# A change to a kernel

A Trainium2 kernel in raw Bass. Each change is traced through the code before it is run; then its result is given, and at the end why.

## The inputs

From the reference program:

~~~python
D_MODEL = 1024
BATCH = 1
SEQ = 256
DEPTH = 2
DEC_BATCH = 8
DEC_SEQ = 4
PAST_LEN = 2048
PAGE_SIZE = 128
D_MIX = D_MODEL
GROUP_W = D_MIX // 4
H_A = 4
HD_A = GROUP_W // H_A
CONV_W = 4
LRU_C = 8.0
H_B = 4
DK_B = GROUP_W // H_B
DV_B = GROUP_W // H_B
H_C = 4
DK_C = GROUP_W // H_C
DV_C = GROUP_W // H_C
H_D = 4
DK_D = GROUP_W // H_D
DV_D = GROUP_W // H_D
CHUNK = 64
ROPE_BASE = 10000.0
D_FF = 2816
N_EXPERTS = 8
TOP_K = 2
D_FF_EXPERT = 1408
N_DENSE = (DEPTH + 1) // 2
N_MOE = DEPTH // 2
ALPHA = (2.0 * DEPTH) ** 0.25
BETA = (8.0 * DEPTH) ** -0.25
LN_EPS = 1e-5
HEAD_EPS = 1e-6
NEG_BIG = -1e30
LB_FLOOR = 1e-30
PROJ_SIZES = (GROUP_W, GROUP_W,
              H_B * DK_B, H_B * DK_B, H_B * DV_B, H_B * DV_B, H_B, H_B,
              H_C * DK_C, H_C * DK_C, H_C * DV_C, H_C * DV_C,
              H_D * DK_D, H_D * DK_D, H_D * DV_D, H_D * DV_D)
D_IN = sum(PROJ_SIZES)
kernel_name = 'hybrid_rglru_mlstm_retnet_hgrn2_decode_step'
~~~

The reference program's inputs, by name, type and shape:

~~~text
x_prompt: float32 [1, 256, 1024]
x_sample: float32 [8, 4, 1024]
state_rglru_h: float32 [2, 8, 256]
state_rglru_conv: float32 [2, 8, 3, 256]
state_mlstm_C: float32 [2, 8, 4, 64, 64]
state_mlstm_n: float32 [2, 8, 4, 64]
state_mlstm_m: float32 [2, 8, 4]
state_ret_S: float32 [2, 8, 4, 64, 64]
state_hgrn_S: float32 [2, 8, 4, 64, 64]
w_in: float32 [2, 1024, 3592]
w_out: float32 [2, 1024, 1024]
ln_mix_g: float32 [2, 1024]
ln_mix_b: float32 [2, 1024]
ln_ffn_g: float32 [2, 1024]
ln_ffn_b: float32 [2, 1024]
conv_w: float32 [2, 4, 256]
conv_b: float32 [2, 256]
lru_wr: float32 [2, 4, 64, 64]
lru_br: float32 [2, 256]
lru_wi: float32 [2, 4, 64, 64]
lru_bi: float32 [2, 256]
lru_lambda: float32 [2, 256]
mlstm_bi: float32 [2, 4]
mlstm_bf: float32 [2, 4]
mlstm_norm_g: float32 [2, 256]
ret_norm_g: float32 [2, 256]
hgrn_lb: float32 [2, 256]
hgrn_norm_g: float32 [2, 256]
ffn_w1: float32 [1, 1024, 2816]
ffn_w3: float32 [1, 1024, 2816]
ffn_w2: float32 [1, 2816, 1024]
moe_router: float32 [1, 1024, 8]
moe_router_b: float32 [1, 8]
moe_w1: float32 [1, 8, 1024, 1408]
moe_w3: float32 [1, 8, 1024, 1408]
moe_w2: float32 [1, 8, 1408, 1024]
~~~

## The kernel

This version passes the check below. Parts that the changes do not touch are left out, as marked.

~~~python
from contextlib import ExitStack
import numpy as np
import concourse.bass as bass
from concourse import mybir
F32 = mybir.dt.float32
U32 = mybir.dt.uint32
ALU = mybir.AluOpType
ACT = mybir.ActivationFunctionType
AX_X = mybir.AxisListType.X
P = 128
D, KT = 1024, 8
SEQ, NB, DSEQ = 256, 8, 4
NS = NB * DSEQ
T = SEQ + NS
DEPTH, GW, NH, HD = 2, 256, 4, 64
# ... lines 16 to 18 left out
NPT = 28
XA, GA, QB, KB, VB, OB, QC, KC, VC, GC, QD, FD, ID, GD = range(0, NPT, 2)
# ... lines 21 to 27 left out
WS = SEQ + P + NS
LEVELS = (64, 32, 16, 8, 4, 2, 1)
NEG = -1e30
# ... lines 31 to 38 left out
SEVEN_GROUPS = ((0, 2), (2, 5), (5, 7))
CAP, NG, GT = 96, 3, 32
HALVES = slice(0, P), slice(P, T)
TH = T // 2
# ... lines 43 to 45 left out
NUP, KH, KD = 11, KT // 2, 11
HALF_OUT, HALF_DOWN = 6, 5
NCH = 4
CH, CO = D_FE // NCH, D // NCH
FT = D_FE // P
SLOT_AT = (((6, 0), (7, 0), (6, T)), ((6, P), (7, P), (7, T)), ((6, SEQ), (7, SEQ), (6, T + P)))
# ... lines 52 to 65 left out
for _name, _n in (("vectors", NVEC), ("state_cols", 160), ("gate_bias", 2 * DEPTH), ("m0", DEPTH * NB),
                  ("router", KT * HR), ("router_bias", NE)):
    COLS[_name] = (sum(n for _, n in COLS.values()), _n)
# ... lines 69 to 75 stand in the diff
x_sum ln_mean_ps ln_sq ln_fold ln_var_ps ln_xc ln_sd ln_xn z_xc dve_chain
y_stored lgp_ps lgp_done logits_ps first_xe xtk_ps xtk_done flag_ready lg_ready xg_zeroed small_zeroed sel_done pos_ps count_ps places_done oh_ready oh_ps
# ... lines 78 to 81 left out
STEPS = {
    "gate_ps": "gates gif mcol mb",
    "gate_dv": "gsb lif abs rows mcol",
    "gate_ac": "exp ln rows mb",
    "lru_ps": "gates",
    "lru_dv": "conv decay om out gelu",
    "lru_ac": "tanh decay sqrt",
    "hg_ps": "L0 L1 L2 L3 L4 L5 L6 L7 L7s vt keys c0 c1 out states var rb",
# ... lines 90 to 96 stand in the diff
    "ml_dv": "qs w01 w23 keys y pstate states ctr vs rr n",
    "ml_ac": "e01 e23 vt sq sd",
    "th_ac": "ga2 ga GD GC OB",
    "mixed": "A D C B",
# ... lines 101 to 115 left out
def shape_tables():
    parts, where, at = [], {}, 0
    def put(name, a):
        nonlocal at
        a = np.asarray(a, np.float32)
        full = np.zeros((P,) + a.shape[1:], np.float32)
        full[:a.shape[0]] = a
        flat = full.reshape(P, -1)
        where[name] = (at, a.shape[0], a.shape[1:])
        parts.append(flat)
        at += flat.shape[1]
    r = np.arange(P)
    put("ident", np.eye(P))
    put("iota8", np.ones((P, 1)) * np.arange(NE)[None])
    put("groupsum", (r[:, None] % HR == np.arange(NE)[None]))
    put("slot0", np.ones((P, 1)) * (CAP * np.arange(NE))[None])
    put("ones", np.ones((P, P)))
    put("lnmean", np.full((P, P), 1.0 / D))
# ... lines 134 to 140 stand in the diff
    rows = r % HD % half
    put("cos", np.cos(ang.astype(np.float64))[rows])
    put("sin", np.sin(ang.astype(np.float64))[rows] * np.where(r % HD < half, -1.0, 1.0)[:, None])
    j = r[:, None]
    i_seq = np.arange(SEQ)[None]
# ... lines 146 to 152 stand in the diff
    w = np.zeros((P, 3, NH))
    w[:, 0] = np.exp(lg[None] * (SEQ - 1 - j))
    w[:, 1] = np.exp(lg[None] * (P - 1 - j))
    w[:, 2] = np.exp(lg[None] * (DSEQ - 1 - j % DSEQ))
    put("retkeyw", w * HD ** -0.5)
# ... lines 158 to 175 left out
def decoder_kernel(nc, A, out, tab, where):
    with ExitStack() as ctx:
        def sb(name, shape):
            return ctx.enter_context(nc.sbuf_tensor(name, shape, F32))
        S = {n: ctx.enter_context(nc.semaphore(n)) for n in SEMAPHORES}
# ... lines 181 to 190 left out
        def ev(tile, l):
            panel = ORDER.index(tile - tile % 2)
            if panel in SEVEN:
                return seven_out(l, SEVEN.index(panel), 1)
            return S["in_ev"], N_IN * l + dense(2 * panel + tile % 2) + 1
# ... lines 196 to 213 left out
        UP = sb("up_slots", [P, 11, 2048])
        OV = sb("overlay", [P, 11264])
        TB = sb("tables", [P, tab.shape[1]])
# ... lines 217 to 223 stand in the diff
        SM = sb("small", [P, 600])
        LC = sb("layer_consts", [P, 16])
        PS = ctx.enter_context(nc.psum_tensor("ps", [P, 8, 512], F32))
        def tb(name):
            at, rows, shape = where[name]
            n = int(np.prod(shape))
            a = TB[0:rows, at:at + n]
            if len(shape) == 2:
                a = a.rearrange("p (a b) -> p a b", a=shape[0])
            return a
        def cut(buf, at, *shape):
            a = buf[:, at:at + int(np.prod(shape))]
            if len(shape) == 2:
                a = a.rearrange("p (a b) -> p a b", a=shape[0])
            if len(shape) == 3:
                a = a.rearrange("p (a b c) -> p a b c", a=shape[0], b=shape[1])
            if len(shape) == 4:
                a = a.rearrange("p (a b c d) -> p a b c d", a=shape[0], b=shape[1], c=shape[2])
            return a
# ... lines 243 to 246 left out
        ident = tb("ident")
        onesc = tb("ones")
        proj = cut(OV, 0, NPT, T)
        mixed = cut(OV, NPT * T, KT, T)
        ROWS = OV[:, (NPT + KT) * T:11264]
        hid = cut(OV, 0, 22, T)
        SQS = [cut(OV, at * T, KT, T) for at in (0, NPT, 0)]
        XS, RSTD, SDEV = (cut(OV, at * T, 1, T)[:, 0] for at in (25, 26, 27))
        scr = UP[:, 6:11, :].rearrange("p a b -> p (a b)")
        XB = [cut(scr, 4410 + 576 * i, 2, T) for i in range(2)]
# ... lines 257 to 266 stand in the diff
        UPW = UPF[:, 0:16 * D_FE].rearrange("p (s n) -> p s n", n=D_FE)
        W1_PAIR = [UPW[:, W1_AT[k]:W1_AT[k] + 2] for k in range(0, KT, 2)]
# ... lines 269 to 296 left out
        UPSUM = [[cut(UPF, 8 * 2048 + 3072 * h + 1024 * i, 2, KH, P) for i in range(3)] for h in range(2)]
        UPB = [UP[:, s:s + 2, :].rearrange("p j (k n) -> p j k n", n=256) for s, _ in UP_SLOTS]
# ... lines 299 to 305 stand in the diff
        DNSUM = cut(UPF, 8 * 2048 - 192 - 3 * KD * P, 3, KD, P)
        WD = [cut(UPF, 2048 * s[0], 2 * KD, 256) for s in DOWN_SLOTS]
        TX = cut(UPF, 7680, 4, KH, TH)
        BLOCKS = [[cut(UPF, at + 512 * j, KH, P) for j in range(7)] for at in SEVEN_AT]
        SEVEN_OUT = [cut(UPF, at, n, TH) for at, n in ((6 * 2048 + 9530, 2), (3584, 3), (6 * 2048 + 9818, 2))]
# ... lines 311 to 313 left out
        PFIN = sb("prompt_states", [P, 3, 2, HD])
        QH = sb("sample_queries", [P, 2, 2, NS])
        GE = sb("end_decay", [P, 2, 1 + NB])
        SC0 = sb("chunk_state", [P, 2, HD])
        N0S = sb("tmp_small", [P, 64])
        rli, rlf, rtmp = ROWS[:, 0:T], ROWS[:, T:2 * T], ROWS[:, 2 * T:3 * T]
        risc = ROWS[:, 3 * T:3 * T + NS]
        rb, rm = SM[:, 0:T], SM[:, T:2 * T]
# ... lines 322 to 328 stand in the diff
        QN, IS = proj[:, GD, 0:2 * NS].rearrange("p (w t) -> p w t", w=2), sb("inter_scale", [P, 2, NS])[:, :, :]
        k_hg, q_hg, b_hg = proj[:, FD:FD + 2], mixed[:, 6:8], proj[:, GA:GA + 2]
        ATALL = mixed[:, 2:6].rearrange("p k t -> p (k t)")
        AT = ATALL[:, 0:2 * NH * P].rearrange("p (c h i) -> p c h i", c=2, h=NH)
        ATs = ATALL[0:NS, 2 * NH * P:2 * NH * P + NH * NS].rearrange("p (h i) -> p h i", h=NH)
# ... lines 334 to 352 left out
        YG = nc.dram_tensor("expert_rows", (NE * CAP, D), F32, kind="Internal").ap()
        block = ctx.enter_context(nc.Block())
# ... lines 355 to 357 left out
            return b[:, :, :, 0], b[:, :, :, 1]
        def right(x, e):
# ... lines 360 to 365 stand in the diff
        def _(sp):
            def x_half_in(i):
                k = slice(4 * i, 4 * i + 4)
# ... lines 369 to 377 left out
            for l in range(DEPTH):
# ... lines 379 to 383 left out
                if l:
                    sp.wait_ge(S["up_ps"], 11)
# ... lines 386 to 392 left out
                for i in range(4):
                    if i >= 2:
                        sp.wait_ge(S["in_ps"], N_IN * l + 2 * i - 2)
# ... lines 396 to 407 left out
                    if i == 2:
                        if l:
                            sp.wait_ge(S["down_ps"], 3)
                        seven_in(0)
                sp.wait_ge(S["in_ps"], N_IN * l + 8)
                seven_in(1)
                sp.wait_ge(*seven_group("sx_pe", l, 0, 2))
                seven_in(2)
                sp.wait_ge(*seven_group("sx_pe", l, 1, 2))
                seven_in(3)
                sp.wait_ge(*seven_group("sx_pe", l, 2, 2))
                dense_in(8)
                sp.wait_ge(*seven_group("sx_pe", l, 3, 2))
                seven_in(4)
                sp.wait_ge(*mark("ml_ps", "states", l))
                refill(5, ("out", l, 3), w_out[l][3])
                sp.wait_ge(S["in_ps"], N_IN * l + dense(2 * 8 + 1) + 1)
                seven_in(5)
                sp.wait_ge(*seven_group("sx_pe", l, 4, 2))
                seven_in(6)
                sp.wait_ge(*seven_group("sx_pe", l, 5, 2))
                seven_in(7)
                sp.wait_ge(*seven_group("sx_pe", l, 6, 2))
                dense_in(13)
                sp.wait_ge(*seven_group("sx_pe", l, 7, 2))
# ... lines 433 to 435 left out
                if l == 0:
                    refill(1, ("up", 0, 1), f_w3[0][0])
                    sp.wait_ge(S["in_ps"], N_IN)
                    refill(0, ("up", 0, 0), f_w1[0][0])
                if l == 0:
                    for n in range(1, NUP):
                        if n == 1:
                            sp.wait_ge(*mark("mixed", "B", 0))
                        elif n == 2:
                            sp.wait_ge(S["out_ps"], 2)
                        elif n > 2:
                            sp.wait_ge(S["up_ps"], n - 2 if n < 8 else n - 1)
                        for j, (s, w) in enumerate(zip(UP_SLOTS[n], (f_w1, f_w3))):
                            refill(s, ("up", n, j), w[0][n])
                        if n == 7:
                            sp.wait_ge(S["up_ps"], 6)
                            down_in(0)
                    sp.wait_ge(S["up_ps"], NUP)
                    down_in(1)
                    for m in range(2, 4):
                        sp.wait_ge(S["down_ps"], m - 1)
                        down_in(m)
            w1, w3, w2 = (A[n][0] for n in ("moe_w1", "moe_w3", "moe_w2"))
            def up_weights(pairs, sems, w, e, step):
                rows = w[e].rearrange("(p k) n -> p k n", k=KT)
                for i in range(KT // 2):
                    sp.wait_ge(step, KT * (e - 1) + 2 * i + 2)
                    sp.dma_start(pairs[i], rows[:, 2 * i:2 * i + 2, :]).then_inc(sems[i], 16)
            def last_down_weights():
                rows = w2[NE - 1].rearrange("(p i) d -> p i d", i=FT)
# ... lines 466 to 468 left out
                sp.dma_start(wide[:, 0:3], rows[:, 0:3, :]).then_inc(w2_last[0], 16)
                sp.wait_ge(S["u1_step"], KT * NE - 1)
                sp.dma_start(wide[:, 3:6], rows[:, 3:6, :]).then_inc(w2_last[1], 16)
                sp.wait_ge(S["u1_step"], KT * NE)
                sp.dma_start(wide[:, 6:8], rows[:, 6:8, :]).then_inc(w2_last[2], 16)
                sp.dma_start(pair, rows[:, 9:FT, :]).then_inc(w2_last[3], 16)
                sp.wait_ge(S["dn_step"], FT * (NE - 1))
                sp.dma_start(W2ALL[:, 7:8, :], rows[:, 8:9, :]).then_inc(w2_last[2], 16)
            def down_weights(e):
                rows = w2[e].rearrange("(p i) d -> p i d", i=FT)
                for j, (i, end) in enumerate(W2_PARTS):
                    sp.wait_ge(S["dn_step"], FT * (e - 1) + end)
                    sp.dma_start(W2ALL[:, i:end, :], rows[:, i:end, :]).then_inc(w2_full[j], 16)
            def first_pair(pairs, sems, w, i):
                rows = w[0].rearrange("(p k) n -> p k n", k=KT)
                sp.dma_start(pairs[i], rows[:, 2 * i:2 * i + 2, :]).then_inc(sems[i], 16)
# ... lines 485 to 487 left out
            sp.wait_ge(S["in_ps"], 2 * N_IN)
            first_pair(W1_PAIR, w1_full, w1, 0)
            sp.wait_ge(*mark("mixed", "B", 1))
            for i in range(1, 4):
                first_pair(W1_PAIR, w1_full, w1, i)
            sp.wait_ge(S["out_ps"], HALF_OUT + 1)
            first_pair(W3_PAIR, w3_full, w3, 0)
            sp.wait_ge(S["out_ps"], HALF_OUT + 2)
            first_pair(W3_PAIR, w3_full, w3, 1)
            first_down_part(1)
            sp.wait_ge(S["out_ps"], HALF_OUT + 5)
            first_pair(W3_PAIR, w3_full, w3, 2)
            sp.wait_ge(S["out_ps"], HALF_OUT + 6)
            first_pair(W3_PAIR, w3_full, w3, 3)
            first_down_part(3)
            sp.wait_ge(S["x_ready"], 6 * KT)
# ... lines 504 to 526 left out
        def _(pool):
# ... lines 528 to 544 left out
            for l in range(DEPTH):
# ... lines 546 to 550 left out
                if l:
                    pool.wait_ge(S["states_stored"], 16 * STORES * l)
                for kind in range(3):
                    pool.dma_start(S0[:, kind], A["states"][l, kind]).then_inc(S["s0_in"], 16)
                if l:
                    pool.wait_ge(S["out_ps"], 1)
                    for n in range(2):
                        for i in range(4):
# ... lines 559 to 566 stand in the diff
                values(VM_ML, 0)
                if l == 0:
                    for e in range(NE):
                        pool.dma_start(XG[CAP * e:CAP * e + CAP, :], tab[0:CAP, 0:D]).then_inc(S["xg_zeroed"], 16)
                pool.wait_ge(*mark("lru_dv", "out", l))
                pool.wait_ge(*mark("hg_ac", "vt", l))
                values(VM_HG, 2)
                pool.wait_ge(*mark("ret_ac", "vt", l))
                pool.wait_ge(*mark("ml_dv", "rr", l))
                values(VM_RET, 1)
                def store(dst, src, **kw):
                    pool.dma_start(dst, src, **kw).then_inc(S["states_stored"], 16)
# ... lines 579 to 581 left out
                pool.wait_ge(*mark("ml_dv", "states", l))
                store_states(0)
                store(out["mlstm_m"][l], M1[0:P:HR, :])
                pool.wait_ge(*mark("hg_dv", "states", l))
# ... lines 586 to 588 left out
                pool.wait_ge(*mark("ret_dv", "states", l))
# ... lines 590 to 612 left out
            for i, name in enumerate(("ln_ffn_g", "ln_ffn_b")):
                pool.dma_start(LNROWS[:, i], A[name][1:2, :].to_broadcast([P, D])).then_inc(S["ln_rows_in"], 16)
# ... lines 615 to 626 left out
            pool.wait_ge(S["states_stored"], 16 * DEPTH * STORES)
        @block.tensor
        def _(pe):
            def mm(o, lhsT, rhs, start=True, stop=True):
                return pe.matmul(o, lhsT, rhs, start=start, stop=stop)
# ... lines 632 to 636 left out
            def mean(q, h, evicted, count):
# ... lines 638 to 644 left out
                mm(PS[:, 6, c], tb("lnmean"), X[:, 7, c], False, True).then_inc(S["ln_mean_ps"], 1)
# ... lines 646 to 658 left out
            def x_half(q, h, k):
                pe.wait_ge(S["x_ready"], 2 * KT * q + KT * h + k + 1)
            def mix(l):
                A_, B_, C_ = 2, 4, 6
                def need(name, step):
                    pe.wait_ge(*mark(name, step, l))
                def end(ins, name, step):
                    done(ins, name, step, l)
                def tile_ready(i):
# ... lines 668 to 670 left out
                    if panel - 1 in SEVEN:
                        q = SEVEN.index(panel - 1)
                        pe.wait_ge(*seven_group("sx_ac", l, q, max(g for g in range(3) if (3 * q + g) % 2 == bank)))
                    elif panel:
                        pe.wait_ge(S["in_ev"], N_IN * l + dense(i - 2) + 1)
                    return DENSE_SLOT[panel]
                def proj_tile(i, *cols):
# ... lines 678 to 681 left out
                    if cols[-1].stop == T:
                        last.then_inc(S["in_ps"], 1)
                def tile_piece(i, k0, k1):
# ... lines 685 to 687 left out
                    if k1 == KT:
                        last.then_inc(S["in_ps"], 1)
                def seven(q, start, end):
# ... lines 691 to 694 left out
                    for j in range(start, end):
                        g = 0 if j < 2 else 1 if j < 5 else 2
                        at = j - SEVEN_GROUPS[g][0]
# ... lines 698 to 700 left out
                        if at == 0:
                            if g == 2:
                                pe.wait_ge(*seven_group("sx_ac", l, q, 0))
                            elif SEVEN[q] - 1 in SEVEN:
                                pe.wait_ge(*seven_group("sx_ac", l, q - 1, g + 1))
                            else:
                                pe.wait_ge(S["in_ev"], N_IN * l + dense(2 * SEVEN[q] - 2 + bank) + 1)
                        if j == 2:
                            pe.wait_ge(S["sx_t"], 4 * l + 4)
# ... lines 710 to 720 left out
                        if j + 1 == SEVEN_GROUPS[g][1]:
                            last.then_inc(S["sx_pe"], 1)
                def rows_of(h):
                    return HD * (h % 2), h // 2
                def tokens(t):
                    return P if t < 2 else NS
# ... lines 727 to 745 left out
                def gate_heads():
                    need("hg_dv", "m0")
                    for n in range(NH):
                        r, p = rows_of(n)
                        last = mm(PS[r:r + HD, A_ + p, 0:NS], head_row(n, HD), risc[HR * n:HR * n + HR])
                    end(last, "gate_ps", "mb")
                def head_row(n, width):
                    c = HR * n
                    return ident[c:c + HR, c:c + 1].to_broadcast([HR, width])
# ... lines 755 to 762 stand in the diff
                        mm(o[:, P:SEQ], sel, row[:, P:SEQ], False, False)
                    for o, sel, row in heads:
                        mm(o[:, SEQ:SEQ + P], sel, row[:, P:SEQ], False, False)
                    for o, sel, row in heads:
                        last = mm(o[:, SEQ + P:WS], sel, row[:, SEQ:T], False, True)
# ... lines 768 to 775 left out
                def values(bank, kind, tile, name):
                    pe.wait_ge(*ev(tile + 1, l))
# ... lines 778 to 790 left out
                def keys(bank, src, name):
# ... lines 792 to 819 left out
                def carried(o, p, carry, q):
                    for b in range(NB):
                        c = slice(DSEQ * b, DSEQ * b + DSEQ)
                        for h in range(2):
                            r = slice(HD * h, HD * h + HD)
                            last = mm(o[h][:, SEQ + DSEQ * b:SEQ + DSEQ * b + DSEQ], carry(r, p, b), q[r, p, c],
# ... lines 826 to 832 stand in the diff
                    return lambda r, p, b: s0(kind)[r, p, b, :]
                def prompt_state(o, rhs, buf, p, h):
                    mm(o, key(buf, 0, 2 * p + h), rhs(0, 2 * p + h), True, False)
                    return mm(o, key(buf, 1, 2 * p + h), rhs(1, 2 * p + h), False, True)
                def sample_states(bank, buf, vm, nth, name, pairs=(0, 1)):
                    if 0 in pairs:
                        pe.wait_ge(S["vm_ready"], 3 * l + nth)
# ... lines 840 to 866 left out
                def level_sample(bank):
                    for p in range(2):
                        for h in range(2):
# ... lines 870 to 880 stand in the diff
                    end(last, name, "mean")
                def head_var(bank, sq, name):
                    for n in range(NH):
                        r, p = rows_of(n)
                        last = mm(PS[HR * n:HR * n + HR, bank, 0:T], tb("headmean")[r:r + HD, r:r + HR], sq[r:r + HD, p])
# ... lines 886 to 891 left out
                if l == 0:
# ... lines 893 to 897 left out
                    for h, sem in enumerate((S["first_panel_in"], full[0])):
# ... lines 899 to 906 left out
                        for b in range(2):
# ... lines 908 to 912 left out
                            if h:
                                last.then_inc(S["in_ps"], 1)
                else:
# ... lines 916 to 927 left out
                    tile_out(3, lambda k: slot(1)[:, k, 0:P], KT, X, c=second).then_inc(S["in_ps"], 1)
# ... lines 929 to 949 left out
                pe.wait_ge(*ev(QB + 1, l))
# ... lines 951 to 981 left out
                for p in range(2):
                    if p:
# ... lines 984 to 991 stand in the diff
                tile_piece(16, 6, 7)
                sample_states(B_, 0, VM_ML, 1, "ml_ps", (1,))
                tile_piece(16, 7, 8)
                need("hg_dv", "m6")
# ... lines 996 to 1005 stand in the diff
                seven(4, 2, 3)
# ... lines 1007 to 1012 stand in the diff
                seven(4, 3, 7)
                need("hg_ac", "vt")
                need("hg_dv", "hk")
                keys(B_, XB[1], "hg_ps")
# ... lines 1017 to 1083 left out
            for l in range(DEPTH):
                mix(l)
                pe.wait_ge(S["in_ev"], N_IN * (l + 1))
                first, second = LN_HALVES[2 * l]
                out = S["out_x"], HALF_OUT * l
                def out_tile(u, b, c, bank):
                    for n, k in enumerate((0, 1, 6, 7, 4, 5, 2, 3)):
                        last = mm(PS[:, bank + b, c], slot(2 + u)[:, k, b * P:b * P + P], mixed[:, k, c], n == 0, n == KT - 1)
                    if b:
                        last.then_inc(S["out_ps"], 1)
                pe.wait_ge(full[2], loaded["out", l, 0])
                for part in ((0, 1, 6, 7, 4, 5), (2, 3)):
                    for b in range(2):
                        for n, k in enumerate(part):
                            if b == 0 and n % 2 == 0:
                                pe.wait_ge(S["mixed"], 4 * l + (n // 2 + 1 if len(part) > 2 else 4))
                            last = mm(PS[:, b, 0:T], slot(2)[:, k, b * P:b * P + P], mixed[:, k], k == 0, k == 3)
                last.then_inc(S["out_ps"], 1)
# ... lines 1102 to 1374 left out
            def last_slots():
                pe.wait_ge(S["gh_ready"], 1)
                for t in range(3):
                    n = P if t < 2 else NS
                    for g in range(NG):
                        bank, at = SLOT_AT[t][g]
# ... lines 1381 to 1458 left out
            with pe.Else():
# ... lines 1460 to 1476 left out
                for e in range(NE):
                    if e:
                        pe.wait_ge(S["moe_h"], FT * e)
                    mm(PS[:, 0, 0:T], ident[0:NE, e:e + 1].to_broadcast([NE, P]), GROW).then_inc(S["d_gate_ps"], 1)
# ... lines 1481 to 1515 left out
        def _(act):
            def f(o, i, fn, **kw):
                return act.activation(o, i, fn, **kw)
# ... lines 1519 to 1533 left out
            def shift_tiles(q, l, h, b, tiles):
                c = LN_HALVES[q][h]
                for k in tiles:
                    act.wait_ge(S["ln_xn"], 2 * KT * q + KT * h + k + 1)
                    f(X[:, k, c], X[:, k, c], ACT.Identity, bias=vec[b][:, KT * l + k:KT * l + k + 1]
                      ).then_inc(S["x_ready"], 1)
# ... lines 1540 to 1542 left out
            def mix(l):
                def need(name, step):
                    act.wait_ge(*mark(name, step, l))
                def end(ins, name, step):
                    done(ins, name, step, l)
                def tile(i):
                    n = ORDER[i // 2] + i % 2
                    act.wait_ge(S["in_ps"], N_IN * l + dense(i) + 1)
                    f(proj[:, n], PS[:, 3 if l and i == 2 else i % 2, 0:T], ACT.Copy).then_inc(S["in_ev"], 1)
                def seven(q, g):
                    act.wait_ge(*seven_group("sx_pe", l, q, g))
# ... lines 1554 to 1556 left out
                    f(SEVEN_OUT[g], PS[:, (3 * q + g) % 2, 0:n * TH].rearrange("p (n t) -> p n t", n=n), ACT.Copy
                      ).then_inc(S["sx_ac"], 1)
# ... lines 1559 to 1563 left out
                def decays(bank, h0, step):
                    need("ml_ps", step)
                    for h in (h0, h0 + 1):
                        o = PS[:, bank + h - h0]
                        f(E[:, h, 0:SEQ], o[:, 0:SEQ], ACT.Exp, bias=mcol[:, 0, 0, h:h + 1])
                        f(E[:, h, SEQ:SEQ + P], o[:, SEQ:SEQ + P], ACT.Exp, bias=mcol[:, 1, 0, h:h + 1])
                        last = f(E[0:NS, h, SEQ + P:WS], o[0:NS, SEQ + P:WS], ACT.Exp, bias=mcol[0:NS, 2, 0, h:h + 1])
# ... lines 1571 to 1579 stand in the diff
                tile(0)
                need("gate_dv", "abs")
                end(f(rtmp, rtmp, ACT.Exp, scale=-1.0), "gate_ac", "exp")
# ... lines 1583 to 1587 left out
                act.wait_ge(*ev(QD + 1, l))
# ... lines 1589 to 1633 left out
                end(f(h_[:, :, 0:WC], r_[:, :, 0:WC], ACT.Tanh), "lru_ac", "decay")
                seven(3, 1)
# ... lines 1636 to 1641 stand in the diff
                f(XB[1], XB[1], ACT.Exp)
                f(GE[:, :, 0:1], b_hg[:, :, SEQ - 1:SEQ], ACT.Exp)
# ... lines 1644 to 1659 left out
                act.wait_ge(*ev(GA + 1, l))
# ... lines 1661 to 1672 left out
                act.wait_ge(*ev(GD + 1, l))
# ... lines 1674 to 1677 left out
                act.wait_ge(*ev(GC + 1, l))
# ... lines 1679 to 1682 left out
                act.wait_ge(*ev(OB + 1, l))
# ... lines 1684 to 1695 left out
            for l in range(DEPTH):
# ... lines 1697 to 1705 left out
                else:
# ... lines 1707 to 1711 left out
                    act.wait_ge(S["states_stored"], 16 * STORES * DEPTH)
# ... lines 1713 to 1765 left out
            with act.If(sparse):
# ... lines 1767 to 1770 left out
                def rows_out(e):
# ... lines 1772 to 1774 left out
                    for g in range(NG):
                        f(YB[:, g], PS[:, (0 if e == NE - 2 else 3 * ((e + 1) % 2)) + g, 0:CO], ACT.Copy).then_inc(S["y_ev"], 1)
                    act.wait_ge(S["y_ev"], NG * (e + 1))
                    dst = YG[CAP * e:CAP * e + CAP, :].rearrange("(g t) (c n) -> c t g n", g=NG, c=NCH)
                    for c in range(NCH):
                        act.dma_start(dst[c], YB[GT * c:GT * c + GT, :, :]).then_inc(S["y_sent"], 16)
# ... lines 1781 to 1800 left out
        def _(v):
# ... lines 1802 to 1809 left out
            tt, ts, stt, cp = v.tensor_tensor, v.tensor_scalar, v.scalar_tensor_tensor, v.tensor_copy
# ... lines 1811 to 1868 left out
            def center(q, h):
# ... lines 1870 to 1872 left out
                for i in range(2):
                    x4 = X[:, 4 * i:4 * i + 4, c]
                    tt(x4, x4, PS[:, 6, c].unsqueeze(1).to_broadcast([P, 4, n]), SU).then_inc(S["ln_xc"], 1)
# ... lines 1876 to 1893 left out
            def mix(l):
                def need(name, step):
                    v.wait_ge(*mark(name, step, l))
                def end(ins, name, step):
                    done(ins, name, step, l)
# ... lines 1899 to 1929 left out
                def gate_cols():
                    need("gate_ps", "mcol")
                    cp(mcol[:, 0:2], PS[:, 6, 0:16].rearrange("p (t k h) -> p t k h", t=2, k=2))
                    end_wait(cp(mcol[0:NS, 2], PS[0:NS, 6, 16:24].rearrange("p (k h) -> p k h", k=2)), "gate_dv", "mcol")
                def conv():
                    v.wait_ge(*ev(XA + 1, l))
# ... lines 1936 to 1990 left out
                def gelu_out():
                    need("th_ac", "ga")
# ... lines 1993 to 2003 stand in the diff
                    need(name.replace("_dv", "_ps"), "s" + step[1:])
                    w, ws = WT[:, 2 * p:2 * p + 2, 0:SEQ + P], WT[0:NS, 2 * p:2 * p + 2, SEQ + P:WS]
                    sc, scs = PS[:, bank:bank + 2, 0:SEQ + P], PS[0:NS, bank:bank + 2, SEQ + P:WS]
# ... lines 2007 to 2015 left out
                def keys(bank, buf, name):
                    need(name.replace("_dv", "_ps"), "keys")
                    for t in range(3):
                        n = P if t < 2 else NS
                        dst = KTK[0:n, buf, t, :].rearrange("p (h d) -> p h d", h=NH)
# ... lines 2021 to 2043 left out
                def mlstm_spread():
                    need("ml_ps", "var")
# ... lines 2046 to 2053 stand in the diff
                    for p in range(2):
                        last = tt(s0(0)[:, p], s0(0)[:, p], cs[:, p].unsqueeze(2).to_broadcast([P, NB, HD]), M)
                    link(last)
                    end(tt(OUTC[:, 74:90].rearrange("p (b w) -> p w b", b=NB), tmp,
# ... lines 2058 to 2065 left out
                def forget():
                    v.wait_ge(*ev(FD + 1, l))
# ... lines 2068 to 2103 left out
                def merge(e, bank):
# ... lines 2105 to 2110 left out
                    for odd in range(2):
                        dst = ATALL[:, 0:2 * NH * P].rearrange("p (c o i) -> p c o i", o=2, i=P)[:, :, odd]
# ... lines 2113 to 2143 left out
                def token_sums():
                    if l:
                        v.wait_ge(S["x_ready"], 4 * KT)
                        v.wait_ge(S["down_ps"], 3)
# ... lines 2148 to 2153 left out
                    tt(TX[:, 2], b12, b22, SU).then_inc(S["sx_t"], 1)
                    tt(TX[:, 3], TX[:, 1], b21, SU).then_inc(S["sx_t"], 1)
                def panel_sums(q, steps=(0, 1, 2, 3)):
                    w11, w12, w22, w21, s2, s4, s1 = BLOCKS[SEVEN_BUF[q]]
                    if 0 in steps:
                        v.wait_ge(S[f"sx_in_{SEVEN_BUF[q]}"], loaded["seven", l, q])
                        tt(s1, w21, w22, AD).then_inc(S["sx_w"], 1)
                        v.wait_ge(*seven_sum(l, q, 0))
                    if 1 in steps:
                        tt(s2, s1, w11, AD).then_inc(S["sx_w"], 1)
                    if 2 in steps:
                        tt(w21, w21, w11, AD).then_inc(S["sx_w"], 1)
                    if 3 in steps:
                        v.wait_ge(*seven_sum(l, q, 1))
                        tt(s4, s2, w12, AD).then_inc(S["sx_w"], 1)
                (p1, p2), (p4, p5, p6), (p7, p3) = ([a[:, i] for i in range(a.shape[1])] for a in SEVEN_OUT)
                def first_outputs(q):
                    tile = ORDER[SEVEN[q]]
                    v.wait_ge(*seven_group("sx_ac", l, q, 1))
                    tt(proj[:, tile, 0:TH], p1, p2, AD)
                    sig(tt(p6, p6, p1, SU), *seven_out(l, q, 0))
                def last_outputs(q):
                    tile = ORDER[SEVEN[q]]
                    v.wait_ge(*seven_group("sx_ac", l, q, 2))
# ... lines 2178 to 2185 left out
                if l:
                    v.wait_ge(S["states_stored"], 16 * STORES * l)
# ... lines 2188 to 2192 left out
                end(cp(gsb, PS[:, 2, 0:T]), "gate_dv", "gsb")
                token_sums()
                gate_bias()
                if l == 0:
# ... lines 2197 to 2202 stand in the diff
                boundary(1)
                gate_rows()
# ... lines 2205 to 2220 left out
                v.wait_ge(*ev(QB + 1, l))
# ... lines 2222 to 2254 left out
                need("hg_ac", "ends")
                tt(XB[0], XB[0], q_, M)
# ... lines 2257 to 2264 stand in the diff
                weights(6, 1, "ret_dv", "w23")
                panel_sums(5)
                need("hg_ps", "keys")
                cp(KTK[:, 0, 0:2, :], PS[:, 4, :].rearrange("p (t c) -> p t c", t=2))
# ... lines 2269 to 2273 left out
                end_wait(cp(SC0[:, :, :], PS[:, 4, 0:P].rearrange("p (a v) -> p a v", a=2)), "hg_dv", "c0")
# ... lines 2275 to 2325 left out
            def down_weight_sum(m, i):
# ... lines 2327 to 2329 left out
                if i == 0:
                    if m == 0:
                        v.wait_ge(S["up_ps"], NUP - 1)
# ... lines 2333 to 2361 left out
            def hidden_sums(g):
# ... lines 2363 to 2367 left out
                v.wait_ge(S["ffn_h"], k + n)
# ... lines 2369 to 2373 left out
            for l in range(DEPTH):
                mix(l)
                everything, (first, second) = slice(0, T), LN_HALVES[2 * l]
                def out_part(nth, u, c, bank):
                    v.wait_ge(S["out_ps"], HALF_OUT * l + nth)
                    residual(u, c, bank, S["out_x"])
                    if u < 3:
                        tile_sum(u, c, (S["out_x"], HALF_OUT * l + nth))
# ... lines 2382 to 2385 left out
                v.wait_ge(S["out_x"], HALF_OUT * l + 4)
# ... lines 2387 to 2389 left out
                if l == 0:
                    scale(0, 0, 0, "ln_mix_g")
                    out_part(6, 3, second, 2)
                    v.wait_ge(S["out_x"], HALF_OUT)
# ... lines 2394 to 2399 left out
                    v.wait_ge(S["x_ready"], KT + KH)
                    tt(t1, x12, x11, SU).then_inc(S["x_sums"], 1)
                    scale_tiles(0, 0, 1, "ln_mix_g", range(6, KT))
                else:
# ... lines 2404 to 2407 left out
                    v.wait_ge(S["out_x"], 2 * HALF_OUT)
# ... lines 2409 to 2500 left out
                    tile_sum(0, everything, (S["down_x"], 1))
                    down_panel(1, 1, 5, 4)
                    tile_sum(1, everything, (S["down_x"], 2))
                    down_panel(2, 2, 0, 3)
                    tile_sum(2, first, (S["down_x"], 3))
                    tile_sum(2, second, (S["down_x"], 3))
# ... lines 2507 to 2584 left out
            with v.If(sparse):
                def tokens(e):
                    v.wait_ge(S[f"xgt_in_{e % 2}"], 64 * ((e + 1) // 2))
                    if e >= 2:
                        v.wait_ge(S["u3_step"], KT * (e - 1))
                    for g in range(NG):
                        last = v.transpose(XE[e % 2][:, :, GT * g:GT * g + GT],
                                           XGT[e % 2][:, g].rearrange("p (n k) -> p k n", k=KT))
                    last.then_inc(S["xe_done"], 1)
# ... lines 2594 to 2616 left out
                for e in range(NE):
# ... lines 2618 to 2622 left out
                    else:
# ... lines 2624 to 2631 left out
                        for t in range(3):
                            bank, at = SLOT_AT[t][2]
# ... lines 2634 to 2746 left out
def _results(r):
    c = r["columns"].transpose(0, 2, 1)
    def rows(at, shape):
# ... lines 2750 to 2762 left out
def kernel(**inputs):
# ... lines 2764 to 2770 left out
    tables, where = shape_tables()
# ... lines 2772 to 2777 left out
~~~

## The check

Each version is built for the chip and then run in the instruction-level simulator with its race detector on. The run must end, and the outputs must be finite and agree with the reference within bounds. A version can fail by a data race, a semaphore race, a deadlock, NaN or inf, wrong values, a read of memory that it has not written, or a refusal by the build. The simulator fills memory that was never written with NaN and refuses most reads of bytes that still belong to an earlier tile. The race detector takes semaphore waits and drains, with what follows from them, as order. Queue order serves between TensorE's matmuls and transposes, except in the row-tile case below; on another engine it does not order a compute instruction's write after an earlier compute instruction's read, whatever the distance. It also counts as data races, when nothing orders them, two engines on one PSUM bank and 32-partition quadrant, reads included; two matmuls from different row tiles of one tiling mode into one bank and quadrant; and two Pool instructions in which different Q7 cores both read or both write the same 16 partitions, the cores being counted from each operand's start partition. A wait on an engine's compute instruction covers its earlier compute instructions. Most reads of SBUF or PSUM bytes last written under another tensor's name are refused, padding included.

## Change 1, to the kernel above

~~~diff
--- before.py
+++ after.py
@@ -69,7 +69,7 @@
 NCOL = sum(n for _, n in COLS.values())
 SEMAPHORES = """
 early_tables_in tables_in columns_in x_in_0 x_in_1 first_panel_in spin_ready gate_weights_in levels_zeroed lru_in s0_in prep prep_exp
-in_ps in_ev sx_in_0 sx_in_1 sx_t sx_w sx_pe sx_ac sx_dv out_ps out_x up_ps ffn_h down_ps down_x x_ready mixed vm_ready states_stored
+in_ps in_ev sx_in_0 sx_in_1 sx_t sx_w sx_pe sx_ac sx_dv swap_in out_ps out_x up_ps ffn_h down_ps down_x x_ready mixed vm_ready states_stored
 w_sums dw_sums x_sums h_sums ffn_pe ffn_dv ffn_ac
 gate_ps gate_dv gate_ac lru_ps lru_dv lru_ac hg_ps hg_dv hg_ac ret_ps ret_dv ret_ac ml_ps ml_dv ml_ac
 th_ac
@@ -90,7 +90,7 @@
     "hg_dv": "kneg kb q x0 x1 l0 x2 l1 m0 x3 l2 m1 x4 l3 m2 m3 x5 l4 m4 x6 l5 m5 l6 m6 ends m7 hk m7s "
              "keys c0 c1 y states rr n",
     "hg_ac": "kexp qtanh ln z0 z1 z2 z3 z4 z5 z6 ends vt sq sd",
-    "ret_ps": "swap_k swap_q s01 s23 keys vt out pstate states mean var rb",
+    "ret_ps": "s01 s23 keys vt out pstate states mean var rb",
     "ret_dv": "rot_k rot_q qs w01 w23 keys y pstate states ctr rr n",
     "ret_ac": "vt sq sd",
     "ml_ps": "ma01 ma23 s01 s23 vt keys out pstate states mean var rb",
@@ -134,7 +134,7 @@
     put("before", r[:, None] < r[None])
     put("headmean", (r[:, None] // HD == r[None] // HD) / HD)
     half = HD // 2
-    put("swap", r[:, None] == (r[None] // HD) * HD + (r[None] % HD + half) % HD)
+    put("room", np.zeros((P, P)))
     pos = np.concatenate([np.arange(SEQ), PAST + np.tile(np.arange(DSEQ), NB)]).astype(np.float32)
     inv = (np.float32(10000.0) ** (-np.arange(half, dtype=np.float32) / np.float32(half))).astype(np.float32)
     ang = (pos[None, :] * inv[:, None]).astype(np.float32)
@@ -146,7 +146,9 @@
     s_i = np.arange(NS)[None]
     sample_ok = (j < NS) & (j // DSEQ == s_i // DSEQ) & (j <= s_i)
     dist = np.concatenate([i_seq - j, np.arange(P)[None] - j, np.where(sample_ok, s_i - j, -1)], 1)
-    put("causal", np.where(dist >= 0, 0.0, NEG))
+    put("causal", np.where(j >= r[None], 0.0, NEG))
+    put("causal_sample", np.where(sample_ok, 0.0, NEG))
+    put("causal_room", np.zeros((P, SEQ)))
     lg = np.log1p(-(2.0 ** (-5.0 - np.arange(NH))))
     decay = np.exp(lg[None, :, None] * np.maximum(dist, 0)[:, None, :]) * (dist >= 0)[:, None, :]
     put("retdecay", decay * HD ** -0.5)
@@ -217,7 +219,7 @@
         X = sb("x", [P, KT, T])[:, :, :]
         CO_ = sb("columns", [P, NCOL])
         OUTC = sb("out_cols", [P, 96])
-        MB = sb("mix_or_moe", [P, 8576])
+        MB = sb("mix_or_moe", [P, 8588])
         WG = sb("gate_weights", [P, KT, HR])
         LW = sb("lru_weights", [P, 2, 2, P])
         M1 = sb("mlstm_m_new", [P, 1 + NB])
@@ -257,10 +259,11 @@
         LVL = [cut(scr, 5562 + 576 * i, 2, T) for i in range(4)]
         E = cut(scr, 7866, NH, WS)
         lg_hg = cut(scr, 9530, 2, T)
-        VT = cut(MB, 0, 3, 6 * P)
-        KTK = cut(MB, 2304, 2, 3, 2 * P)
-        S0 = cut(MB, 3840, 3, 2 * NB * HD)
-        WT = cut(MB, 6912, NH, WS)
+        VT = cut(MB, 0, 3, 6 * P + NH)
+        KTK = cut(MB, 2316, 2, 3, 2 * P)
+        S0 = cut(MB, 3852, 3, 2 * NB * HD)
+        WT = cut(MB, 6924, NH, WS)
+        VALUES_AT = ((0, HD + 1), (NH * (HD + 1), HD), (NH * (HD + 1) + 2 * P, HD))
         UPF = UP[:, :, :].rearrange("p a b -> p (a b)")
         W1 = [UPF[:, D_FE * i:D_FE * (i + 1)] for i in W1_AT]
         W3 = [UPF[:, D_FE * i:D_FE * (i + 1)] for i in W3_AT]
@@ -299,7 +302,7 @@
         S1B = [cut(UPF, 5 * 2048 + 2 * TH * i, 2, TH) for i in range(2)]
         S5B = cut(UPF, 5 * 2048 + 4 * TH, 2, TH)
         CB = cut(UPF, 5 * 2048 + 6 * TH, 2, 3, TH)
-        TD = [cut(MB, 0, KD, TH), cut(MB, KD * TH, KD, TH), None, cut(MB, 6912, KD, TH)]
+        TD = [cut(MB, 0, KD, TH), cut(MB, KD * TH, KD, TH), None, cut(MB, 6924, KD, TH)]
         T3D = [cut(MB, 2 * KD * TH, 2, TH), cut(MB, 2 * KD * TH + 2 * TH, 2, TH)]
         T3D += [cut(OV, (NPT + KT) * T + 2 * TH * i, 2, TH) for i in range(3)] + [cut(OV, 22 * T + 3 * TH, 1, TH)]
         S1D, U2D, U3D = (OV[:, 22 * T + TH * i:22 * T + TH * i + TH] for i in range(3))
@@ -322,7 +325,7 @@
         gsb = cut(scr, 5562 + 3 * 576, 1, T)[:, 0]
         mcol = SM[:, 2 * T:2 * T + 24].rearrange("p (t k h) -> p t k h", t=3, k=2)
         xpad, xc_, r_, ig_, a_, h_, om_ = (cut(scr, 630 * i, 2, WP) for i in range(7))
-        rotmp = cut(MB, 6912, 2, T), cut(MB, 6912 + 576, 2, T)
+        rotmp = cut(MB, 6924, 2, T), cut(MB, 6924 + 576, 2, T)
         VM = [UP[0:NS, 5, :], scr[0:NS, 0:2048], scr[0:NS, 2048:4096]]
         VM = [x.rearrange("p (h b v) -> p h b v", h=NH, b=NB) for x in VM]
         VM_ML, VM_HG, VM_RET = VM
@@ -360,6 +363,9 @@
             return x.rearrange("p (n h s) -> p n h s", h=2, s=LEVELS[e])[:, :, 1]
         def right_only(x, e):
             return x.rearrange("p (n s) -> p n s", s=LEVELS[e])
+        def values_of(kind, rows, t):
+            at, step = VALUES_AT[kind]
+            return VT[rows, t, at:at + NH * step].rearrange("p (h v) -> p h v", v=step)[:, :, 0:HD]
         def s0(kind):
             return S0[:, kind].rearrange("p (a b v) -> p a b v", a=2, b=NB)
         @block.sync
@@ -559,8 +565,7 @@
                             weight_sum(n, i)
                 def values(vm, kind):
                     pool.tensor_tensor(
-                        vm, VT[0:NS, 2, kind * 256:kind * 256 + 256].rearrange("p (h v) -> p h v", h=NH)
-                        .unsqueeze(2).to_broadcast([NS, NH, NB, HD]),
+                        vm, values_of(kind, slice(0, NS), 2).unsqueeze(2).to_broadcast([NS, NH, NB, HD]),
                         tb("batchmask").unsqueeze(1).unsqueeze(3).to_broadcast([NS, NH, NB, HD]),
                         ALU.mult).then_inc(S["vm_ready"], 1)
                 pool.wait_ge(*mark("ml_ac", "vt", l))
@@ -755,8 +760,9 @@
                 def decays(bank, h0, step):
                     heads = [(PS[:, bank + i], head_row(h0 + i, P), rb[HR * (h0 + i):HR * (h0 + i) + HR]) for i in range(2)]
                     for o, sel, row in heads:
-                        mm(o[:, 0:P], ident, tb("causal")[:, 0:P], True, False)
-                        mm(o[:, SEQ:WS], ident, tb("causal")[:, SEQ:WS], False, False)
+                        pe.matmul(o[:, 0:P], tb("causal"), ident, start=True, stop=False, is_transpose=True)
+                        pe.matmul(o[:, SEQ:SEQ + P], tb("causal"), ident, start=False, stop=False, is_transpose=True)
+                        mm(o[:, SEQ + P:WS], ident, tb("causal_sample"), False, False)
                     for o, sel, row in heads:
                         mm(o[:, 0:P], sel, row[:, 0:P], False, False)
                     for o, sel, row in heads:
@@ -826,7 +832,10 @@
                                       False, b == NB - 1)
                     return last
                 def value(kind):
-                    return lambda t, h: VT[0:tokens(t), t, kind * 256 + h * HD:kind * 256 + h * HD + HD]
+                    at, step = VALUES_AT[kind]
+                    return lambda t, h: VT[0:tokens(t), t, at + h * step:at + h * step + HD]
+                def value_and_one(t, h):
+                    return VT[:, t, h * (HD + 1):(h + 1) * (HD + 1)]
                 def key(buf, t, h):
                     return KTK[0:tokens(t), buf, t, h * HD:h * HD + HD]
                 def state(kind):
@@ -870,11 +879,6 @@
                             r = slice(HD * h, HD * h + HD)
                             last = mm(PS[0:NS, bank + h, p * NS:p * NS + NS], k_hg[r, p, SEQ:T], q_hg[r, p, SEQ:T])
                     end(last, "hg_ps", "L7s")
-                def swap(bank, tile, name):
-                    pe.wait_ge(*ev(tile + 1, l))
-                    for p in range(2):
-                        last = mm(PS[:, bank + p, 0:T], tb("swap"), proj[:, tile + p])
-                    end(last, "ret_ps", name)
                 def head_mean(bank, y, name):
                     for p in range(2):
                         last = mm(PS[:, bank + p, 0:T], tb("headmean"), y[:, p])
@@ -984,8 +988,7 @@
                         tile_piece(16, 3, 6)
                     for h in range(2):
                         r = slice(HD * h, HD * h + HD)
-                        prompt_state(PS[r, C_, p * HD:p * HD + HD], value(0), 0, p, h)
-                        prompt_state(PS[r, C_, P + p:P + p + 1], lambda t, n: onesc[:, 0:1], 0, p, h)
+                        prompt_state(PS[r, C_, p * (HD + 1):(p + 1) * (HD + 1)], value_and_one, 0, p, h)
                         last = mm(PS[r, C_, P + 8 + 8 * p:P + 16 + 8 * p], key(0, 2, 2 * p + h), tb("batchmask"))
                 end(last, "ml_ps", "pstate")
                 sample_states(B_, 0, VM_ML, 1, "ml_ps", (0,))
@@ -996,10 +999,7 @@
                 level(7, A_)
                 need("ml_dv", "states")
                 level_sample(C_)
-                swap(B_, KC, "swap_k")
                 proj_tile(17)
-                need("hg_dv", "m7")
-                swap(A_, QC, "swap_q")
                 seven(4, 0, 2)
                 need("hg_dv", "m7s")
                 head_mean(C_, Y_ML, "ml_ps")
@@ -1007,6 +1007,7 @@
                 need("ret_dv", "rot_k")
                 values(B_, 2, ID, "hg_ps")
                 need("ret_dv", "rot_q")
+                need("hg_dv", "m7")
                 scores(A_, QC, KC, 0, "ret_ps", "s01")
                 need("ml_dv", "ctr")
                 scores(C_, QC, KC, 1, "ret_ps", "s23")
@@ -1571,9 +1572,11 @@
                     end(last, "ml_ac", "e" + step[2:])
                 def values(bank, kind, name):
                     need(name.replace("_ac", "_ps"), "vt")
-                    c = slice(kind * 256, kind * 256 + 256)
-                    f(VT[:, 0:2, c], PS[:, bank, :].rearrange("p (t n) -> p t n", t=2), ACT.Copy)
-                    end(f(VT[0:NS, 2, c], PS[0:NS, bank + 1, 0:256], ACT.Copy), name, "vt")
+                    at, step = VALUES_AT[kind]
+                    dst = VT[:, 0:2, at:at + NH * step].rearrange("p t (h v) -> p t h v", v=step)[:, :, :, 0:HD]
+                    f(dst, PS[:, bank, :].rearrange("p (t h v) -> p t h v", t=2, h=NH), ACT.Copy)
+                    end(f(values_of(kind, slice(0, NS), 2), PS[0:NS, bank + 1, 0:256].rearrange("p (h v) -> p h v", h=NH),
+                          ACT.Copy), name, "vt")
                 def head_dev(bank, sd, name):
                     need(name.replace("_ac", "_ps"), "var")
                     end(f(sd, PS[:, bank, 0:T], ACT.Sqrt, bias=HEAD_EPS), name, "sd")
@@ -1636,6 +1639,13 @@
                 seven(3, 2)
                 need("lru_dv", "om")
                 end(f(om_[:, :, 0:WC], om_[:, :, 0:WC], ACT.Sqrt, scale=-1.0), "lru_ac", "sqrt")
+                need("ml_ps", "out")
+                for i, tile_at in enumerate((KC, QC)):
+                    act.wait_ge(*ev(tile_at + 1, l))
+                    for block in range(0, P, HD // 2):
+                        other = block ^ HD // 2
+                        act.dma_start(rotmp[i][block:block + HD // 2], proj[other:other + HD // 2, tile_at:tile_at + 2]
+                                      ).then_inc(S["swap_in"], 16)
                 tile(16)
                 need("hg_dv", "ends")
                 f(XB[0], b_hg, ACT.Exp)
@@ -1993,11 +2003,11 @@
                     link(ts(GELU, GELU, 0.5, 0.5, M, AD))
                     link(tt(GELU, GELU, ga, M))
                     end(tt(mixed[:, 0:2], mixed[:, 0:2], GELU, M), "mixed", "A")
-                def rotate(bank, tile, step):
-                    need("ret_ps", "swap_" + step[4:])
-                    x, tmp2 = proj[:, tile:tile + 2], rotmp[step == "rot_q"]
+                def rotate(i, tile, step):
+                    x, tmp2 = proj[:, tile:tile + 2], rotmp[i]
+                    v.wait_ge(S["swap_in"], 128 * l + 64 * i + 64)
                     sin, cos = (tb(n).unsqueeze(1).to_broadcast([P, 2, T]) for n in ("sin", "cos"))
-                    tt(tmp2, PS[:, bank:bank + 2, 0:T], sin, M)
+                    tt(tmp2, tmp2, sin, M)
                     link(tt(x, x, cos, M))
                     end_wait(tt(x, x, tmp2, AD), "ret_dv", step)
                 def weights(bank, p, name, step):
@@ -2046,8 +2056,9 @@
                     end(stt(SD_ML, rlf, HEAD_EPS, PS[:, 6, 0:T], M, AD), "ml_dv", "vs")
                 def mlstm_pstate():
                     need("ml_ps", "pstate")
-                    cp(PFIN[:, 0], PS[:, 6, 0:P].rearrange("p (a v) -> p a v", a=2))
-                    cp(OUTC[:, 72:74], PS[:, 6, P:P + 2])
+                    sums = PS[:, 6, 0:2 * HD + 2].rearrange("p (a v) -> p a v", a=2)
+                    cp(PFIN[:, 0], sums[:, :, 0:HD])
+                    cp(OUTC[:, 72:74], sums[:, :, HD])
                     cs = IS[:, :, DSEQ - 1:NS:DSEQ]
                     n0 = STC[:, 128 + 16 * l:144 + 16 * l].rearrange("p (b w) -> p w b", b=NB)
                     tt(tmp, n0, cs, M)
@@ -2197,6 +2208,7 @@
                     series_on(7, 5)
                 forget()
                 queries()
+                v.memset(VT[:, 0:2, HD:NH * (HD + 1):HD + 1], 1.0)
                 link(v.memset(ATALL, 0.0))
                 decay_sums()
                 boundary(0)
@@ -2257,8 +2269,8 @@
                 end(tt(XB[1], XB[1], k_, M), "hg_dv", "hk")
                 lru_scan()
                 merge_sample()
-                rotate(4, KC, "rot_k")
-                rotate(2, QC, "rot_q")
+                rotate(0, KC, "rot_k")
+                rotate(1, QC, "rot_q")
                 end(tt(QH[:, 1], proj[:, QC:QC + 2, SEQ:T], tb("retinter"), M), "ret_dv", "qs")
                 center(6, Y_ML, "ml_dv")
                 weights(2, 0, "ret_dv", "w01")
~~~

### Trace

1. Hunks in order.
 - `SEMAPHORES` gains `swap_in`; `ret_ps` loses `swap_k swap_q`.
 - Tables: `swap` becomes `room` (P×P); `causal` splits into 128 + 32 + 256 columns.
 - `MB` goes from 8576 to 8588 floats; `VT`, `KTK`, `S0`, `WT`, `TD[3]` and `rotmp` shift; `VALUES_AT` and `values_of` are added.
 - Pool `values` reads through `values_of`.
 - PE `decays` builds its mask with two transposing matmuls and one plain one.
 - `value`, `value_and_one` and `pstate` use 65-column blocks of `VT`.
 - PE `swap` goes; `need("hg_dv", "m7")` moves down to `scores(A_, ...)`.
 - ACT `values` writes with a stride; ACT issues eight DMAs into `rotmp`.
 - DVE `rotate` waits on `swap_in`; `mlstm_pstate` reslices bank 6; a memset puts ones into `VT`.

2. Table widths. `causal` was WS = 256 + 128 + 32 = 416 columns and is now 128 + 32 + 256 = 416. `room` is as wide as `swap`. Later offsets do not move.

3. `MB` layout. `VT` takes 3 × 772 = 2316, `KTK` 1536 up to 3852, `S0` 3072 up to 6924, `WT` 4 × 416 = 1664 up to 8588. That is exactly the new size. `rotmp` runs 6924 to 8076. `TD[3]` ends at 6924 + 11 × 144 = 8508. `T3D` in `MB` ends at 3168 + 576 = 3744. All fit; growth is 48 bytes per partition.

4. Does the transposed mask come out the right way round? `causal[j, r]` is 0 where j >= r. The stationary operand is `causal` and the moving one `ident`, so out[j, i] = causal[i, j], which is 0 where i >= j. The old test was i_seq - j >= 0: equal. The data is fp32, and the PSUM page of the Trainium skill says an fp32 transpose does set the written bits; the rule of never accumulating is for 1- and 2-byte elements. The first has `start=True`, which clears the bank, so the second at `SEQ:SEQ + P` and the sample mask at `SEQ + P:WS` overwrite. Columns `P:SEQ` have clear bits, so `mm(o[:, P:SEQ], sel, ...)` overwrites there; no mask is needed as i >= 128 > j. The values agree.

5. Ones in `VT`. The slice `HD:NH * (HD + 1):HD + 1` is 64, 129, 194, 259 for t = 0 and 1. Head h reads columns 65h to 65h + 64, its last being 65h + 64: 64, 129, 194, 259. ACT kind 0 writes `[:, :, :, 0:HD]`, so it leaves those columns alone. Kind 1 starts at 260 and kind 2 at 516, ending at 772. Is the memset ordered after the layer 0 FFN reads of `TD[0]` and `TD[1]`? `token_sums` runs before it with `v.wait_ge(S["down_ps"], 3)`, which covers down panels 0, 1 and 2. PE's later wait on the DVE `keys` or weights steps covers the memset. It closes.

6. `pstate`. Bank 6 gets p = 0 at columns 0:65 and p = 1 at 65:130; the batchmask sums stay at 136:144 and 144:152. Each group ends before the next `start`, which clears bits and not data. `sums[:, :, 0:HD]` and `sums[:, :, HD]` have shapes [P,2,64] and [P,2], matching `PFIN[:, 0]` and `OUTC[:, 72:74]`. Correct.

7. PE banks after `swap` goes. `level(7, A_)` fills bank 2 and DVE step `m7` reads it; `need("hg_dv", "m7")` still stands before `scores(A_, ...)`. Bank 4 is refilled by `values(B_, 2, ID, ...)` after `need("ml_dv", "states")` and `need("ret_dv", "rot_k")`. Nothing between them writes those banks in the printed lines.

8. The swap DMAs. `block ^ HD // 2` is `block ^ 32`: 0↔32, 64↔96, which is the old permutation. `block` is local to `mix`, so the outer Block object survives. Both sides are [32, 2, 288] in SBUF with partitions in dim 0: legal. Is `WT` still being read when they land? `need("ml_ps", "out")` stands in front, and the PE reads of the mLSTM weights end there. Sources are guarded by `act.wait_ge(*ev(tile_at + 1, l))`. Whether that wait can block ACT ahead of `tile(16)` depends on `ORDER`, which is left out.

9. Does the `swap_in` count name the right DMAs? Each issue does `.then_inc(S["swap_in"], 16)`; four per tile make 64, eight per layer 128. DVE waits `128 * l + 64 * i + 64`: layer 0 at 64 for KC and 128 for QC, layer 1 at 192 and 256. The totals agree, so nothing hangs on the count.

10. What makes the first 64 belong to KC? ACT's loop issues four KC DMAs, then only `act.wait_ge(*ev(QC + 1, l))`, then four QC DMAs. No wait on `swap_in` and none on `rot_k` lies between, so all eight can be in flight on one semaphore. The DMA page says completion is not FIFO per issuing engine, that increments come from SDMA engines finishing independently, and that two DMAs in flight sharing one semaphore can pass a wait before the earlier has landed. With three KC DMAs finished (48) and one QC DMA finished (16), the value is 64 while a quarter of `rotmp[0]` is still old.

11. What follows? `rotate(0, KC, "rot_k")` passes at 64, then `tt(tmp2, tmp2, sin, M)` reads `rotmp[0]`, and `tt(x, x, cos, M)` overwrites `proj[:, KC]` while a KC DMA may still be reading it. So the same gap leaves accesses unordered too; its root is a wait that different increments can meet. The second wait, at 128, is the total and is sound. Layer 1's 192 has the same defect, from a base of 128.

12. Could an earlier DVE wait separate the tiles? A wait on ACT's queue between the groups would, or the groups could have their own semaphores. The printed loop has neither, and the passing code keeps separate ones such as `x_in_0 x_in_1` and `sems[i]` for pieces waited on apart.

13. Weighing. Masks, the 65-column blocks, the `MB` layout and bank reuse close. The intermediate wait on `swap_in` stays open on any schedule with both groups issued, and it is met in layer 0. The forecast is a semaphore race at the KC wait; the data race on `rotmp[0]` is its consequence and ranks second, and a deadlock through the unseen `ORDER` ranks third.

Verdict before the run: it fails with a semaphore race (chance of passing: 10 in 100).

### Result

The version failed with a semaphore race.

~~~text
SemaphoreRace: DVE (I-10885) waits for semaphore $122 swap_in >= 64, which can be met by Activation (I-9520) (incremented it to 16), Activation (I-9521) (incremented it to 32), Activation (I-9522) (incremented it to 48), Activation (I-9523) (incremented it to 64) and also by Activation (I-9525) (incremented it to 80), Activation (I-9526) (incremented it to 96), Activation (I-9527) (incremented it to 112), Activation (I-9528) (incremented it to 128): on hardware the wait may pass after either.
~~~

## Trying a fix

Step 10 found this fault. I-9520 to I-9523 are the four KC copies, I-9525 to I-9528 the four QC copies, and both groups can meet DVE's `swap_in >= 64`. Waiting for the layer's full 128 suffices, because `rotate(1, ...)` directly follows `rotate(0, ...)`.

~~~diff
--- before.py
+++ after.py
@@ -2006,5 +2006,5 @@
                 def rotate(i, tile, step):
                     x, tmp2 = proj[:, tile:tile + 2], rotmp[i]
-                    v.wait_ge(S["swap_in"], 128 * l + 64 * i + 64)
+                    v.wait_ge(S["swap_in"], 128 * l + 128)
                     sin, cos = (tb(n).unsqueeze(1).to_broadcast([P, 2, T]) for n in ("sin", "cos"))
                     tt(tmp2, tmp2, sin, M)
~~~

All eight increments of a layer are now counted, so no other copy can stand in, and every copy has landed before `proj` or `rotmp` changes. Layer 1's copies come after its `ml_ps` `out` step, which likely follows layer 0's wait. DVE needs QC earlier, but the old PE issued `swap_q` before any wait on `rot_k`, so a cycle is unlikely. The transposed mask and the unseen orders around `VT` and `WT` remain as risks hidden until now. Chance of passing: 77 in 100.

The patched version passed the check.

The run confirms that waiting for the layer's whole 128 closes the race in the simulator; the patched version was not run on a chip. The patch cures the fault but adds more order than needed: `rotate(0, KC, "rot_k")` now also waits for the `QC` copies, which it does not read. The wait in `rotate` serves both layers, so layer 1 is mended too. Layer 1's copies cannot fill layer 0's count: they wait for PE's layer 1 `out` step, and PE passes layer 0's `need("ret_dv", "rot_q")` before it reaches layer 1. The try's view that the fuller wait closes no cycle rested partly on `ORDER`, which is left out; that the patched version finishes bears it out. Neither the transposing mask nor the `VT` layout was tested alone.

## Why change 1 failed

The deciding rule is in the Trainium skill's DMA page: two DMAs in flight must not share a semaphore whose intermediate value is waited on, because early completions of the later one fill the count.

Before the change, `rotate` waited for a named PE step, `swap_k` or `swap_q`, signalled by `end(last, "ret_ps", name)` after that tile's matmuls.

A chip would be exposed too: the page reports stale partitions measured on trn2 from this pattern.

The trace in hindsight. Step 10 decided it, with step 9's totals. Step 12 lists ways to keep the two groups apart; the patch needs neither, because a wait for the total does not have to tell the groups apart.

Step 8's doubt about `ORDER` rested on left-out lines; the patched version keeps that same ACT wait before `tile(16)` and finishes, so the deadlock ranked third did not occur in the simulator. Step 11's possible data race on `rotmp[0]` has the same root, and no race is reported for the patched version. The simulator pass agrees with steps 4 to 7, on masks, ones, `pstate` and banks, since the repair leaves those lines alone. Layer 1's old wait at 192 had the same form as the one at 64; the message names only the latter.

To carry over. When a change moves data by DMA and waits for part of what is in flight on one semaphore, check that no later DMA on that semaphore can be issued before the awaited ones have landed; matching totals do not show which DMA supplied the count.
